# A change to a kernel

A Trainium2 kernel in raw Bass. Each change is traced through the code before it is run; then its result is given, and at the end why.

## The inputs

From the reference program:

~~~python
D_MODEL = 1024
BATCH = 1
SEQ = 1024
DEPTH = 1
DEC_BATCH = 8
DEC_SEQ = 8
PAST_LEN = 1024
PAGE_SIZE = 128
M_HEADS = 4
M_DK = 128
M_DV = 128
M_QK_WIDTH = M_HEADS * M_DK
M_WIDTH = M_HEADS * M_DV
MLSTM_CHUNK = 64
A_GROUPS = ((128, 1), (512, 4), (2048, 16))
A_HPG = 4
A_HD = 64
A_HEADS = len(A_GROUPS) * A_HPG
A_WIDTH = A_HEADS * A_HD
A_OUT_WIDTH = A_HPG * A_HD
A_BLOCK = 128
ROPE_THETA = 10000.0
D_FF = 2816
EPS = 1e-6
COL_SIZES = (M_QK_WIDTH, M_QK_WIDTH, M_WIDTH, M_HEADS, M_HEADS, M_WIDTH,
             A_WIDTH, A_WIDTH, A_WIDTH, D_MODEL, D_MODEL)
D_IN = sum(COL_SIZES)
kernel_name = "mlstm_dilated_swa_gated_macaron_step"
F32 = jnp.float32
_drawn_inputs = setup_inputs
def setup_inputs(seed: int = 0) -> dict:
    key = jax.random.key(seed)
    ks = jax.random.split(key, 32)
    def nrm(k, shape, scale):
        return jax.random.normal(k, shape, F32) * scale
    def gain(k, shape):
        return 1.0 + 0.02 * jax.random.normal(k, shape, F32)
    win_shape = lambda w: (DEPTH, DEC_BATCH, min(w, PAST_LEN), 2, A_HPG, A_HD)
    return {
        "x_prompt": nrm(ks[0], (BATCH, SEQ, D_MODEL), 1.0),
        "x_sample": nrm(ks[1], (DEC_BATCH, DEC_SEQ, D_MODEL), 1.0),
        "state_mlstm_C": nrm(ks[2], (DEPTH, DEC_BATCH, M_HEADS, M_DV, M_DK), 0.5),
        "state_mlstm_n": nrm(ks[3], (DEPTH, DEC_BATCH, M_HEADS, M_DK), 0.5),
        "state_mlstm_m": nrm(ks[4], (DEPTH, DEC_BATCH, M_HEADS), 1.0),
        "cache_win128_kv": nrm(ks[5], win_shape(A_GROUPS[0][0]), 1.0),
        "cache_win512_kv": nrm(ks[6], win_shape(A_GROUPS[1][0]), 1.0),
        "cache_win2048_kv": nrm(ks[7], win_shape(A_GROUPS[2][0]), 1.0),
        "g_ffn1": gain(ks[8], (DEPTH, D_MODEL)),
        "w1_gate": nrm(ks[9], (DEPTH, D_MODEL, D_FF), D_MODEL ** -0.5),
        "w1_up": nrm(ks[10], (DEPTH, D_MODEL, D_FF), D_MODEL ** -0.5),
        "w1_down": nrm(ks[11], (DEPTH, D_FF, D_MODEL), D_FF ** -0.5),
        "g_mix": gain(ks[12], (DEPTH, D_MODEL)),
        "w_in": nrm(ks[13], (DEPTH, D_MODEL, D_IN), D_MODEL ** -0.5),
        "b_igate": nrm(ks[14], (DEPTH, M_HEADS), 0.1),
        "b_fgate": 3.0 + 3.0 * jax.random.uniform(ks[15], (DEPTH, M_HEADS), F32),
        "g_mhead": gain(ks[16], (DEPTH, M_WIDTH)),
        "w_up_m": nrm(ks[17], (DEPTH, M_WIDTH, D_MODEL), M_WIDTH ** -0.5),
        "w_up_a": nrm(ks[18], (DEPTH, A_OUT_WIDTH, D_MODEL), A_OUT_WIDTH ** -0.5),
        "w_out": nrm(ks[19], (DEPTH, D_MODEL, D_MODEL), D_MODEL ** -0.5),
        "g_ffn2": gain(ks[20], (DEPTH, D_MODEL)),
        "w2_gate": nrm(ks[21], (DEPTH, D_MODEL, D_FF), D_MODEL ** -0.5),
        "w2_up": nrm(ks[22], (DEPTH, D_MODEL, D_FF), D_MODEL ** -0.5),
        "w2_down": nrm(ks[23], (DEPTH, D_FF, D_MODEL), D_FF ** -0.5),
        "g_final": gain(ks[24], (D_MODEL,)),
    }
def setup_inputs(seed=0):
    import zlib
    import numpy as np
    out = dict(_drawn_inputs(seed))
    spreads = {}
    factors = {'g_ffn1': 4.366,
     'g_mhead': 48.738,
     'g_ffn2': 7.614,
     'g_final': 8.134,
     'cache_win128_kv': 8.0,
     'cache_win512_kv': 8.0,
     'cache_win2048_kv': 8.0,
     'w_up_a': 4.216}
    for name, (base, spread) in spreads.items():
        noise = np.random.default_rng([zlib.crc32(name.encode()), seed]).standard_normal(out[name].shape)
        drawn = base * np.exp(spread * noise) if base else spread * noise
        out[name] = jnp.asarray(drawn.astype(out[name].dtype))
    for name, factor in factors.items():
        out[name] = (out[name] * factor).astype(out[name].dtype)
    return out
~~~

## The kernel

This version passes the check below. Parts that the changes do not touch are left out, as marked.

~~~python
from contextlib import ExitStack
import numpy as np
import concourse.bass as bass
from concourse import mybir
F32 = mybir.dt.float32
F32R = mybir.dt.float32r
BF16 = mybir.dt.bfloat16
ALU = mybir.AluOpType
ACT = mybir.ActivationFunctionType
AX = mybir.AxisListType
P = 128
D = 1024
KT = D // P
SEQ, NB, T = 1024, 8, 8
SAMP = NB * T
TOK = SEQ + SAMP
F = 2816
FFN_ITERS = F // (2 * P)
CHUNKS = ((0, 384), (384, 384), (768, TOK - 768))
NC = len(CHUNKS)
H = 4
DK = 128
HD = 64
# ... lines 24 to 35 left out
PU_F = 6 * FFN_ITERS
PU_UP = PU_F + 20 * NC
PU_FFN2 = PU_UP + KT * NC
AU_IF = 24 * FFN_ITERS
AU_V = AU_IF + NC
AU_OUT = AU_V + 5 * 9
AU_FFN2 = AU_OUT + KT * NC
# ... lines 43 to 48 stand in the diff
PAIRS_BEFORE = (0, PU_F, PU_FFN2, PU_FFN2 + 6 * FFN_ITERS)
C_ONES, C_ID, C_G, C_GM, C_EPS, C_ONE, C_BI, C_BF, C_MS, C_N = 0, 128, 256, 288, 292, 293, 294, 295, 296, 297
M_CAUSAL, M_SAMPLE, M_BLOCK, M_N = 0, 128, 192, 200
A_BAND, A_PAIR, A_ID, A_SAMP, A_N = 0, 256, 384, 512, 512 + 1176
SROW = H * T
KEYS_S = 128 + 512 + 512 + 24
SC_WIDTH = (152, 512, 512)
SC_KEY = (0, 152, 664)
# ... lines 57 to 63 left out
UNITS = attention_units()
NU = len(UNITS)
# ... lines 66 to 69 left out
def program(nc, stream, xT, cols, masks, amasks, cos_t, sin_t, state_in, m_in, kc_in, vc_in,
            y_out, c_out, m_out, cs_out, ms_out, kr_out, va_out):
    dram = lambda name, shape: nc.dram_tensor(name, shape, F32).ap()
    zqko = dram("zqko", (12, P, TOK))
    zgate = dram("zgate", (16, P, TOK))
    qr = dram("qr", (G, 2, P, TOK))
    x_kept = dram("x_kept", (P, KT, TOK))
# ... lines 77 to 79 left out
    rows = dram("rows", (3, H, TOK))
    mix = dram("mix", (6, P, TOK))
    o_att = dram("o_att", (SEQ, G, H, HD + 2))
    ctx = ExitStack()
    with ctx:
        at = [16512]
        def place(name, shape, dt=F32, offset=None):
            size = int(np.prod(shape[1:])) * (2 if dt == BF16 else 4)
            size = -(-size // 32) * 32
            o = at[0] if offset is None else offset
            t = nc.alloc_sbuf_tensor_at(name, shape, dt, offset=o)
            if offset is None:
                at[0] += size
            return t
        def overlay(base):
            o = [base]
            def put(name, shape, dt=F32):
                t = place(name, shape, dt, o[0])
                o[0] += -(-int(np.prod(shape[1:])) * (2 if dt == BF16 else 4) // 32) * 32
                assert o[0] <= 229344, (name, o[0])
                return t
            return put
# ... lines 102 to 113 left out
        TEMP = at[0]
        put = overlay(TEMP)
# ... lines 116 to 118 left out
        put = overlay(TEMP)
        stage = put("stage", [P, 2, 2, 384])
        svm = put("svm", [P, 2, 2, DK + 1])
        sva = put("sva", [P, 2, H, HD + 1])
        at[0] = TEMP + 10496
# ... lines 124 to 129 stand in the diff
        W32 = P + T
        zi = put("zi", [32, W32])
        zf = put("zf", [32, W32])
        gna = put("gna", [32, W32])
# ... lines 134 to 138 left out
        lrow = put("lrow", [1, 2, 32])
# ... lines 140 to 145 stand in the diff
            for t, name in ((qT, "qT"), (kT, "kT"), (nM, "nM"), (nm, "nm"), (Wd, "Wd"), (qw, "qw")):
                t.append(put(f"{name}{s}", [P, TOK]))
            v1.append(put(f"v1_{s}", [P, 9, DK + 1]))
            for t, name in ((hn, "hn"), (oT, "oT")):
                t.append(put(f"{name}{s}", [P, TOK]))
            Cs.append(put(f"Cs{s}", [P, NB, DK + 1]))
        ss = put("ss", [P, TOK])
        Cp = put("Cp", [P, 2, DK + 1])
        kw = put("kw", [P, 2, DK])
# ... lines 155 to 164 stand in the diff
        qn = put("qn", [P, SAMP])
        put = overlay(16512)
        aqk = put("aqk", [HD, 2, 2, H, SEQ])
        aq, ak = aqk[:, :, 0], aqk[:, :, 1]
        av = put("av", [P, 2, NBLK, H * (HD + 1)])
        ap_ = put("ap_", [P, 2, 512])
# ... lines 171 to 178 stand in the diff
        sqs = put("sqs", [P, G, 2, SAMP])
        sks = put("sks", [P, G, 2, SAMP])
        vnw = put("vnw", [G * T, NB, H * (HD + 1)])
# ... lines 182 to 185 left out
        put = overlay(16512)
# ... lines 187 to 195 left out
        oacc = put("oacc", [P, 2, H, HD + 1])
# ... lines 197 to 207 stand in the diff
        acc_free = sem("acc_free")
        acc_full = sem("acc_full")
        acthi_done = sem("acthi_done")
        amb_ready = sem("amb_ready")
        arg_ready = sem("arg_ready")
        as_full = sem("as_full")
        att_const = sem("att_const")
# ... lines 215 to 217 left out
        c_out_ = [sem(f"c_out_{i}") for i in range(2)]
# ... lines 219 to 225 left out
        exp_ready = sem("exp_ready")
        gM_ready = sem("gM_ready")
        gate_full = sem("gate_full")
# ... lines 229 to 235 left out
        head_done = sem("head_done")
# ... lines 237 to 243 stand in the diff
        hn_ready = sem("hn_ready")
# ... lines 245 to 248 left out
        kw_ready = sem("kw_ready")
        mg_hid = sem("mg_hid")
        mg_ready = sem("mg_ready")
        mix_const = sem("mix_const")
# ... lines 253 to 256 left out
        mx_hid = sem("mx_hid")
        mx_in = [sem(f"mx_in{i}") for i in range(4)]
        mx_ready = sem("mx_ready")
# ... lines 260 to 266 left out
        p_ready = sem("p_ready")
        pair_free = sem("pair_free")
        pm_ready = sem("pm_ready")
        pt_full = sem("pt_full")
        pt_ready = sem("pt_ready")
# ... lines 272 to 274 left out
        rs_read = sem("rs_read")
# ... lines 276 to 288 left out
        soT_ready = sem("soT_ready")
# ... lines 290 to 298 left out
        ss_full = sem("ss_full")
        st_full = sem("st_full")
        std_ready = sem("std_ready")
        stored = [sem(f"stored{i}") for i in range(2)]
# ... lines 303 to 306 left out
        up_full = sem("up_full")
# ... lines 308 to 320 left out
        def _(sp):
# ... lines 322 to 347 left out
            def load_keys(g):
                s = g % 2
                for half in range(2):
                    for dst, src in ((aq, qr), (ak, kr_out)):
                        sp.dma_start(dst[32 * half:32 * half + 32, s],
                                     src[g, half, :, 0:SEQ].rearrange("(h p) t -> p h t", h=H)).then_inc(att_in[s], 16)
            sp.wait_ge(x_saved, 48)
            sp.wait_ge(h_ready, 48)
            sp.wait_ge(stored[0], 16 * 18)
            sp.wait_ge(stored[1], 16 * 18)
            load_keys(0)
            sp.wait_ge(up_full, PU_UP)
            sp.wait_ge(stored[0], 16 * 30)
            sp.wait_ge(stored[1], 16 * 30)
# ... lines 362 to 374 stand in the diff
                                 (kT[s][:], zqko[4 + h]), (qT[s][:], zqko[h]),
                                 (nm[s][:], rows[1, h].unsqueeze(0).to_broadcast([P, TOK])),
                                 (v1[s][:, 0:8], vm[0:SEQ, h].rearrange("(n p) e -> p n e", p=P)),
                                 (v1[s][0:SAMP, 8], vm[SEQ:TOK, h])):
# ... lines 379 to 383 left out
            def load_values(g):
                s = g % 2
                if g == 0:
                    sp.dma_start(av[:, s], va_out[0:SEQ, g].rearrange("(n p) e -> p n e", p=P)).then_inc(att_in[s], 16)
                elif g == 1:
                    v = va_out[0:SEQ, g].rearrange("(q p r) e -> r p q e", p=P, r=4)
                    for r in range(4):
                        sp.dma_start(av[:, s, 2 * r:2 * r + 2], v[r]).then_inc(att_in[s], 16)
# ... lines 392 to 398 stand in the diff
            load_values(1)
            load_head(1)
            load_late(1)
            last_of = [max(u for u, x_ in enumerate(UNITS) if x_[0] == g) for g in range(G)]
            def store_outputs(u):
                g, blk, h0, nh, nk = UNITS[u]
# ... lines 405 to 437 left out
            for w in range(9 * H):
# ... lines 439 to 451 left out
                if h > 0 and c == 6:
# ... lines 453 to 457 left out
                    else:
                        sp.wait_ge(cs_outd, 16 * h)
                        sp.dma_start(smk[:], amasks[0:SROW, A_SAMP:A_N]).then_inc(s_const, 16)
# ... lines 461 to 465 left out
            sp.dma_start(mix[H - 1], ss[:]).then_inc(hm_out, 16)
            sp.wait_ge(hm_out, 16 * H)
            sp.wait_ge(cs_outd, 16 * H)
# ... lines 469 to 474 stand in the diff
                    load_values_s(n)
# ... lines 476 to 478 left out
                if n >= 2:
                    sp.wait_ge(yT_ready, n - 1)
# ... lines 481 to 496 stand in the diff
            sp.wait_ge(soT_ready, NB)
            for h in range(H):
                sp.dma_start(mix[4 + h // 2, 64 * (h % 2):64 * (h % 2) + 64, SEQ:TOK],
                             soT[:, h].rearrange("d b t -> d (b t)")).then_inc(s_out, 16)
            sp.wait_ge(c_out_[0], 16 * 4)
            sp.wait_ge(c_out_[1], 16 * 4)
# ... lines 503 to 518 stand in the diff
                for j in range(3):
                    slab_behind(3 * i + j, j)
            for c in range(NC):
                a, w = CHUNKS[c]
# ... lines 523 to 540 left out
        def _(pe):
            ones = con[:, C_ONES:C_ONES + P]
            ident = con[:, C_ID:C_ID + P]
# ... lines 544 to 603 left out
            for s in range(5):
# ... lines 605 to 619 left out
                if s == 0:
                    for c, (a, w) in enumerate(CHUNKS):
                        v = if_unit(c)
                        pe.wait_ge(acc_free, v + 1)
                        products(bank(4 + v % 4, w), lambda k: (
                            whi[:, S_IF % 3, k * 256:k * 256 + P], wlo[:, S_IF % 3, k * 256:k * 256 + P],
                            h_hi[:, k, a:a + w], h_lo[:, k, a:a + w]), KT).then_inc(acc_full, 1)
            pe.wait_ge(std_ready, 6)
            with pe.Fori(0, 3) as i:
                for j in range(6):
                    pe.wait_ge(slab_ready, 6 * i + (S_F + j + 1))
                    for c in range(NC):
# ... lines 632 to 637 stand in the diff
                    pair_unit(j, c, PU_F + 54 + 3 * j + c, (3 * j + c) % 2)
                    if c == 0:
                        release(gate_full, PU_F + 54 + 3 * j + 1)
            release(up_full, PU_UP)
# ... lines 642 to 644 left out
            def scores(w):
# ... lines 646 to 649 left out
                if w == 0:
                    pe.wait_ge(pair_free, PU_UP + 2)
# ... lines 652 to 688 left out
            def states(w):
# ... lines 690 to 692 left out
                if c < 8:
# ... lines 694 to 696 left out
                    pe.matmul(ps[:, 3, 0:DK + 1], kw[:, w % 2, :], v1[s][:, c, :], start=True, stop=True).then_inc(cu_full, 1)
                else:
                    pe.wait_ge(cp_ready, 8 * h + 8)
                    for q in range(NB):
# ... lines 701 to 704 left out
                        pe.matmul(ps[:, 3 - q % 2, 0:DK + 1], kw[0:SAMP, w % 2, :], vex[:, q, :],
                                  start=True, stop=True).then_inc(su_full, 1)
# ... lines 707 to 716 stand in the diff
                if g == 1:
# ... lines 718 to 720 left out
            def att_scores(u):
                g, blk, h0, nh, nk = UNITS[u]
                s = g % 2
                if u == 0:
                    pe.wait_ge(amb_ready, 1)
                if u == 0 or UNITS[u - 1][0] != g:
                    pe.wait_ge(att_in[s], ATT_IN[g])
                if u >= 2:
                    pe.wait_ge(p_ready, u - 1)
# ... lines 730 to 744 left out
            def att_values(u):
                g, blk, h0, nh, nk = UNITS[u]
# ... lines 747 to 776 left out
            for c in range(NC):
                norm_head(H - 1, c)
            def s_scores(b):
# ... lines 780 to 786 stand in the diff
                pe.wait_ge(s_const, S_CONST)
                pe.wait_ge(s_in[b % 3], 16 * (b // 3 + 1))
                for i, wd in enumerate(SC_WIDTH):
# ... lines 790 to 799 left out
            def s_turn(b):
# ... lines 801 to 803 left out
                for i in range(9):
                    a = 0 if i == 0 else 152 + (i - 1) * P
# ... lines 806 to 811 stand in the diff
                    pe.wait_ge(so_ready, b)
# ... lines 813 to 815 left out
            def s_out_turn(b):
                pe.wait_ge(so_ready, b + 1)
                if b >= 1:
                    pe.wait_ge(soT_ready, b)
# ... lines 820 to 842 left out
            pe.wait_ge(soT_ready, NB)
            jm = [(S_UP + i) % 3 for i in range(3)]
            for c, (a, w) in enumerate(CHUNKS):
                pe.wait_ge(mx_ready, 6 * (c + 1))
                for d in range(KT):
                    unit = PU_UP + KT * c + d
                    par = d % 2
                    pe.wait_ge(pair_free, unit + 1)
                    for k0, nk, full, half in ((0, 4, gate_full, 0), (4, 2, up_full, 1)):
# ... lines 852 to 858 stand in the diff
                j = (S_OUT + s) % 3
                pe.wait_ge(slab_ready, S_OUT + s + 1)
                for c, (a, w) in enumerate(CHUNKS):
                    pe.wait_ge(pair_free, PU_UP + KT * (c + 1) + 2)
                    for dd in range(2):
                        v = AU_OUT + 6 * s + 2 * c + dd
                        pe.wait_ge(acc_free, v + 1)
                        products(bank(4 + v % 4, w), lambda k: (
                            whi[:, j, k * 256 + dd * P:k * 256 + (dd + 1) * P], wlo[:, j, k * 256 + dd * P:k * 256 + (dd + 1) * P],
                            h_hi[:, k, a:a + w], h_lo[:, k, a:a + w]), KT).then_inc(acc_full, 1)
# ... lines 869 to 875 left out
        def _(act):
            eps = con[:, C_EPS:C_EPS + 1]
# ... lines 878 to 908 left out
            def ffn(n):
                pu, fu = (0, 0) if n == 0 else (PU_FFN2, 6 * FFN_ITERS)
                with act.Fori(0, FFN_ITERS) as i:
                    for j in range(2):
                        for c, (a, w) in enumerate(CHUNKS):
                            k = 3 * j + c
                            par = k % 2
                            act.wait_ge(gate_full, 6 * i + (pu + k + 1))
                            act.activation(silu[:, par, 0:w], bank(2 * par, w), ACT.Silu).then_inc(silu_done, 1)
                            act.wait_ge(mul_done, 6 * i + (fu + k + 1))
                            act.activation(act_hi[:, j, a:a + w], bank(2 * par + 1, w), ACT.Copy).then_inc(acthi_done, 1)
# ... lines 920 to 924 left out
            norm(1, lambda c: act.wait_ge(acc_free, 4 + AU_IF - 16 + 8 * c))
# ... lines 926 to 931 stand in the diff
                    rws, tok = (slice(0, P), slice(t * P, (t + 1) * P)) if t < 8 else (slice(SAMP, P), slice(SEQ, TOK))
# ... lines 933 to 937 left out
                if s == 0:
                    for c, (a, w) in enumerate(CHUNKS):
                        act.wait_ge(if_staged, c + 1)
                        act.dma_start(zif[:, a:a + w], zif_s[:, c, 0:w]).then_inc(if_stored, 16)
# ... lines 942 to 949 left out
            def plain(u, kind, pair, c):
                a, w = CHUNKS[c]
                par = u % 2
                if u >= 2:
                    act.wait_ge(stored[par], 16 * (u // 2))
                for half, full in ((0, gate_full), (1, up_full)):
                    act.wait_ge(full, PU_F + u + 1)
                    ins = act.activation(stage[:, par, half, 0:w], bank(2 * par + half, w),
# ... lines 958 to 967 left out
            act.activation(gl[:], ge[:], ACT.Ln, bias=con[0:32, C_ONE:C_ONE + 1]).then_inc(gl_ready, 1)
# ... lines 969 to 972 left out
            act.dma_start(lastrow[0].unsqueeze(1), scan_b[:, 1, 191:192]).then_inc(grow_io, 16)
            act.dma_start(lastrow[1].unsqueeze(1), scan_g[:, 1, 191:192]).then_inc(grow_io, 16)
            act.wait_ge(grow_io, 32)
            act.dma_start(lrow[:], lastrow.unsqueeze(0)).then_inc(grow_io, 16)
            for j in range(6):
                for c, (a, w) in enumerate(CHUNKS):
                    u = 18 + 3 * j + c
                    act.wait_ge(rope_ready, 3 * j + c + 1)
# ... lines 981 to 991 stand in the diff
                    r = slice(8 * h, 8 * h + 8)
# ... lines 993 to 1025 stand in the diff
                if c < 8:
                    act.activation(kw[:, w % 2, :], ps[:, 0, 0:P], ACT.Copy,
                                   scale=ecol[:, h % 2, 2, c:c + 1]).then_inc(kw_ready, 1)
                else:
                    act.activation(kw[0:SAMP, w % 2, :], ps[0:SAMP, 0, 0:P], ACT.Copy).then_inc(kw_ready, 1)
            def head_squares(h):
# ... lines 1032 to 1034 left out
                act.activation(ss[:], hn[h % 2][:], ACT.Square).then_inc(sqh_ready, 1)
# ... lines 1036 to 1042 stand in the diff
            def att_exps(u):
                g, blk, h0, nh, nk = UNITS[u]
# ... lines 1045 to 1048 left out
                for i in range(nh):
                    ins = act.activation(ap_[:, u % 2, i * wd:(i + 1) * wd], ps[:, 4 + u % 2, i * wd:(i + 1) * wd], ACT.Exp,
                                         bias=amx[:, u % 4, i:i + 1])
                ins.then_inc(p_ready, 1)
            def att_copy(u):
# ... lines 1054 to 1056 left out
                act.activation(apt[:, u % 2, :], ps[:, 6, :], ACT.Copy).then_inc(pt_ready, 1)
# ... lines 1058 to 1063 stand in the diff
                    keys(w + 1)
                if w < NU:
                    att_copy(w)
                if w + 1 < NU:
# ... lines 1068 to 1073 left out
                    exps(h + 1)
# ... lines 1075 to 1080 stand in the diff
                    act.wait_ge(st_full, b - 1)
                for i, wd in enumerate(SC_WIDTH):
                    ins = act.activation(spx[:, b % 2, SC_KEY[i]:SC_KEY[i] + wd], ps[0:SROW, i, 0:wd], ACT.Exp,
                                         bias=smx[:, b % 2, 3:4])
# ... lines 1085 to 1101 stand in the diff
            act.wait_ge(ms_stored, 16)
        @block.vector
        def _(dve):
            steps = [0]
            def link(ins):
                steps[0] += 1
                ins.then_inc(dve_step, 1)
                dve.wait_ge(dve_step, steps[0])
            dve.sem_inc(acc_free, 4)
            dve.sem_inc(pair_free, 2)
# ... lines 1112 to 1114 left out
            def norm(n, x_done):
                gains = con[:, C_G + 8 * n:C_G + 8 * n + 8]
                def scaled(c, k):
# ... lines 1118 to 1129 left out
                    ins = dve.scalar_tensor_tensor(htmp[:, q % 2, 0:w], x[:, k, a:a + w], gains[:, k:k + 1],
# ... lines 1131 to 1147 left out
            def ffn(n, norm_step):
# ... lines 1149 to 1155 left out
                def activations(i):
                    for j in range(2):
                        for c, (a, w) in enumerate(CHUNKS):
                            k = 3 * j + c
                            par = k % 2
# ... lines 1161 to 1237 left out
            for j in range(6):
                for c, (a, w) in enumerate(CHUNKS):
# ... lines 1240 to 1242 left out
                    A, B = bank(2 * par, w), bank(2 * par + 1, w)
# ... lines 1244 to 1255 left out
            for c in range(NBLK):
                link(dve.tensor_tensor(mtmp[:, c, :], mrow[:, :, c], lr[:, 1, :, c], ALU.max))
                ins = dve.tensor_tensor(mrow[:, :, c + 1], mtmp[:, c, :], lr[:, 0, :, c], ALU.add)
# ... lines 1259 to 1267 left out
            def args(h):
                s = h % 2
                dve.wait_ge(head_in[s], HEAD_IN * (h // 2 + 1))
                blocks = lambda t: t[:, 0:SEQ].rearrange("p (c t) -> p c t", t=P)
                samples = lambda t: t[:, SEQ:TOK].rearrange("p (b t) -> p b t", t=T)
                nMp, nMs = blocks(nM[s][:]), samples(nM[s][:])
                for c in range(NBLK):
                    dve.scalar_tensor_tensor(Wd[s][:, c * P:(c + 1) * P], nMp[:, c, :], gcol[:, c, h:h + 1],
                                             msk[:, M_CAUSAL:M_CAUSAL + P], ALU.add, ALU.add)
                dve.scalar_tensor_tensor(Wd[s][0:SAMP, SEQ:TOK], nM[s][0:SAMP, SEQ:TOK], gcol[0:SAMP, 8, h:h + 1],
                                         msk[0:SAMP, M_SAMPLE:M_SAMPLE + SAMP], ALU.add, ALU.add)
                dve.tensor_tensor(blocks(qw[s][:]), nMp, mpb[:, h, :].unsqueeze(2).to_broadcast([P, 8, P]), ALU.add)
                dve.tensor_tensor(samples(qw[s][:]), nMs, msb[:, h, :].unsqueeze(2).to_broadcast([P, 8, T]), ALU.add)
                dve.tensor_tensor(ecol[:, s, 0, :], mpb[:, h, :], nMp[:, :, P - 1], ALU.add)
                dve.tensor_tensor(ecol[:, s, 1, :], msb[:, h, :], nMs[:, :, T - 1], ALU.add)
                dve.tensor_tensor(ecol[:, s, 2, :], gcol[:, 0:8, h], nMp[:, :, P - 1], ALU.add)
                link(dve.tensor_tensor(own[:, s, :], nMs[0:SAMP, :, T - 1], msk[0:SAMP, M_BLOCK:M_BLOCK + NB], ALU.mult))
                link(dve.tensor_reduce(wsc[:, s, 0:1], own[:, s, :], AX.X, ALU.add))
                dve.tensor_tensor(wsc[:, s, 1:2], wsc[:, s, 0:1], gcol[0:SAMP, 8, h:h + 1], ALU.add).then_inc(arg_ready, 1)
            def queries(h):
                s = h % 2
                dve.wait_ge(exp_ready, h + 1)
                dve.tensor_tensor(qw[s][:], qT[s][:], qw[s][:], ALU.mult).then_inc(qw_ready, 1)
            def sample_parts(h):
# ... lines 1292 to 1298 left out
                for b in range(NB):
                    ins = dve.tensor_scalar(vex[:, b, :], v1[s][0:SAMP, 8, :], own[:, s, b:b + 1], None, ALU.mult)
                ins.then_inc(samp_ready, 1)
            def weights(w):
                h, c = divmod(w, 9)
# ... lines 1304 to 1310 stand in the diff
                                  ALU.mult).then_inc(pm_ready, 1)
# ... lines 1312 to 1345 left out
            def finish(h):
                dve.wait_ge(rs_ready, h + 1)
                link(dve.scalar_tensor_tensor(ss[:], hn[h % 2][:], con[:, C_GM + h:C_GM + h + 1], ss[:], ALU.mult, ALU.mult))
                dve.tensor_tensor(ss[:], ss[:], oT[h % 2][:], ALU.mult).then_inc(head_done, 1)
            def att_max(u):
                nh = UNITS[u][3]
                dve.wait_ge(as_full, u + 1)
                if u >= 4:
                    dve.wait_ge(o_ready, u - 3)
                dve.tensor_reduce(amx[:, u % 4, 0:nh], ps[:, 4 + u % 2, :].rearrange("p (h k) -> p h k", h=nh), AX.X, ALU.max,
                                  negate=True).then_inc(mx_full, 1)
            def att_out(u):
                nh = UNITS[u][3]
                dve.wait_ge(ov_full, u + 1)
                if u >= 2:
# ... lines 1361 to 1374 stand in the diff
                    weights(w + 1)
                if w + 1 < NU:
                    att_max(w + 1)
# ... lines 1378 to 1382 left out
                if c == 8:
                    sample_states(h)
                    if h + 1 < H:
                        queries(h + 1)
                if w < NU:
                    att_out(w)
                if c == 4 and h > 0:
# ... lines 1390 to 1396 stand in the diff
            for r in range(2):
                for p in range(2):
                    h, rw = 2 * p + r, slice(64 * r, 64 * r + 64)
# ... lines 1400 to 1405 stand in the diff
                for i, wd in enumerate(SC_WIDTH):
# ... lines 1407 to 1448 left out
            def c_out(n):
                s = n % 2
                dve.wait_ge(yt_full, n + 1)
                if n >= 2:
                    dve.wait_ge(c_out_[s], 16 * (n // 2))
# ... lines 1454 to 1456 left out
            for b in range(NB):
# ... lines 1458 to 1461 left out
                if b + 1 < NB:
                    group_weights(b + 1)
                    s_max(b + 1)
                if b > 0:
# ... lines 1466 to 1483 stand in the diff
                    dve.wait_ge(sg_in[n % 2], 16 * (n // 2 + 1))
                    dve.wait_ge(gate_full, PU_UP + n + 1)
# ... lines 1486 to 1488 left out
                    dve.wait_ge(up_full, PU_UP + n + 1)
                    dve.tensor_tensor(B, B, sgate[:, n % 2, 1, 0:w], ALU.mult).then_inc(sg_read, 1)
                    dve.wait_ge(sg_read, n + 1)
                    dve.tensor_tensor(B, B, mgt[:, 0:w], ALU.add).then_inc(mg_ready, 1)
# ... lines 1493 to 1500 stand in the diff
                        d = 2 * s + dd
                        dve.wait_ge(acc_full, v + 1)
                        dve.tensor_tensor(x[:, d, a:a + w], bank(4 + v % 4, w), x[:, d, a:a + w], ALU.add).then_inc(acc_free, 1)
# ... lines 1504 to 1507 left out
def constants():
    ident = np.eye(P, dtype=np.float32)
    t = np.arange(P)
    masks = np.zeros((P, M_N), np.float32)
# ... lines 1512 to 1529 left out
    half = HD // 2
# ... lines 1531 to 1534 left out
def kernel(x_prompt, x_sample, state_mlstm_C, state_mlstm_n, state_mlstm_m,
# ... lines 1536 to 1540 left out
    A = np.asarray
    f32 = np.float32
    ident, masks, am, cos_t, sin_t = constants()
# ... lines 1544 to 1587 left out
    m_in = np.ascontiguousarray(A(state_mlstm_m)[0].T)
# ... lines 1589 to 1597 left out
    ins = dict(stream=stream, xT=xT, cols=cols, masks=masks, amasks=am, cos_t=cos_t, sin_t=sin_t,
               state_in=state_in, m_in=m_in, kc_in=kc_in, vc_in=vc_in)
# ... lines 1600 to 1602 left out
    ins = {k: np.ascontiguousarray(v) for k, v in ins.items()}
    args = [nc.dram_tensor(k, v.shape, F32, kind="ExternalInput").ap() for k, v in ins.items()]
# ... lines 1605 to 1619 left out
~~~

## The check

Each version is built for the chip and then run in the instruction-level simulator with its race detector on. The run must end, and the outputs must be finite and agree with the reference within bounds. A version can fail by a data race, a semaphore race, a deadlock, NaN or inf, wrong values, a read of memory that it has not written, or a refusal by the build. The simulator fills memory that was never written with NaN and refuses most reads of bytes that still belong to an earlier tile. The race detector takes semaphore waits and drains, with what follows from them, as order. Queue order serves between TensorE's matmuls and transposes, except in the row-tile case below; on another engine it does not order a compute instruction's write after an earlier compute instruction's read, whatever the distance. It also counts as data races, when nothing orders them, two engines on one PSUM bank and 32-partition quadrant, reads included; two matmuls from different row tiles of one tiling mode into one bank and quadrant; and two Pool instructions in which different Q7 cores both read or both write the same 16 partitions, the cores being counted from each operand's start partition. A wait on an engine's compute instruction covers its earlier compute instructions. Most reads of SBUF or PSUM bytes last written under another tensor's name are refused, padding included.

## Change 1, to the kernel above

~~~diff
--- before.py
+++ after.py
@@ -43,6 +43,8 @@
 AU_END = AU_FFN2 + 24 * FFN_ITERS
 def v_unit(s, t):
     return AU_IF + 9 * s + t + (NC if s else 0)
+def sums_bank(h, c):
+    return 0 if h < H - 1 else 4 + c
 def if_unit(c):
     return AU_IF + 9 + c
 SUM_BANK = (0, 2, 3)
@@ -124,6 +126,13 @@
         silu = place("silu", [P, 2, 384])
         zif_s = place("zif_s", [8, NC, 384], F32, at[0] - 3072)
         assert at[0] <= 229344
+        at[0] = TEMP + 10496 + 3072
+        msk = place("msk", [P, M_N])
+        gcol = place("gcol", [P, 9, H])
+        mpb = place("mpb", [P, H, 8])
+        msb = place("msb", [P, H, NB])
+        amb = place("amb", [P, 384], BF16)
+        assert at[0] <= 229344
         put = overlay(ACTS)
         cost = put("cost", [P, TOK])
         sint = put("sint", [P, TOK])
@@ -140,6 +149,7 @@
         mrow = put("mrow", [1, H, NBLK + 1])
         mtmp = put("mtmp", [1, NBLK, H])
         mcol = put("mcol", [32, 1])
+        amf = put("amf", [P, 384])
         put = overlay(MIX)
         qT, kT, nM, nm, v1, Wd, qw, hn, oT, Cs = ([] for _ in range(10))
         for s in range(2):
@@ -155,10 +165,6 @@
         Pm = put("Pm", [P, 2, P])
         vex = put("vex", [SAMP, NB, DK + 1])
         den = put("den", [P, P])
-        msk = put("msk", [P, M_N])
-        gcol = put("gcol", [P, 9, H])
-        mpb = put("mpb", [P, H, 8])
-        msb = put("msb", [P, H, NB])
         ecol = put("ecol", [P, 2, 3, 8])
         own = put("own", [SAMP, 2, 8])
         wsc = put("wsc", [SAMP, 2, 2])
@@ -171,8 +177,6 @@
         apt = put("apt", [P, 2, 512])
         ao = put("ao", [P, 2, H, HD + 2])
         amx = put("amx", [P, 4, 4])
-        amf = put("amf", [P, A_SAMP])
-        amb = put("amb", [P, 384], BF16)
         put = overlay(MIX)
         kc = [put("kc0", [P, 2, 1152])]
         vc = [put("vc0", [P, 9, H * (HD + 1)])]
@@ -197,11 +201,14 @@
         yat = put("yat", [P, 2, H * HD])
         yT = put("yT", [P, 2, 2, P])
         put = overlay(ACTS)
-        mx_hi = put("mx_hi", [P, 6, 384], F32R)
-        mx_lo = put("mx_lo", [P, 6, 384], F32R)
+        mx_hi = [put("mx_hi0", [P, 6, 384], F32R)]
+        mx_lo = [put("mx_lo0", [P, 6, 384], F32R)]
         mxin = put("mxin", [P, 4, 384])
         sgate = put("sgate", [P, 2, 2, 384])
         mgt = put("mgt", [P, 384])
+        put = overlay(16512)
+        mx_hi.append(put("mx_hi1", [P, 6, 384], F32R))
+        mx_lo.append(put("mx_lo1", [P, 6, 384], F32R))
         ps = nc.alloc_psum_tensor("ps", [P, 8, 512], F32)
         bank = lambda b, w: ps[:, b, 0:w]
         sem = lambda name: ctx.enter_context(nc.semaphore(name))
@@ -237,7 +244,11 @@
         head_in = [sem(f"head_in{i}") for i in range(2)]
         late_in = [sem(f"late_in{i}") for i in range(2)]
         x_saved = sem("x_saved")
+        gt_full = sem("gt_full")
+        gcol_ready = sem("gcol_ready")
+        wd_ready = sem("wd_ready")
         x_back = sem("x_back")
+        x_back2 = sem("x_back2")
         hhi_ready = sem("hhi_ready")
         hi_split = sem("hi_split")
         hm_out = sem("hm_out")
@@ -362,13 +373,7 @@
             sp.wait_ge(v_stored[0], 16 * 23)
             sp.wait_ge(v_stored[1], 16 * 22)
             sp.wait_ge(grows_out, 16 * (1 + 24))
-            sp.dma_start(msk[:], masks).then_inc(mix_const, 16)
-            for h in range(H):
-                sp.dma_start(gcol[:, 0:8, h], rows[2, h, 0:SEQ].rearrange("(n p) -> p n", p=P),
-                             allow_slow_non_contiguous=True).then_inc(mix_const, 16)
             sp.dma_start(gcol[0:SAMP, 8, :], rows[2, :, SEQ:TOK].rearrange("h p -> p h"), allow_slow_non_contiguous=True).then_inc(mix_const, 16)
-            sp.dma_start(mpb[:], m_out[:, 0:8].unsqueeze(0).to_broadcast([P, H, 8])).then_inc(mix_const, 16)
-            sp.dma_start(msb[:], m_in.unsqueeze(0).to_broadcast([P, H, NB])).then_inc(mix_const, 16)
             def load_head(h):
                 s = h % 2
                 for dst, src in ((nM[s][:], rows[0, h].unsqueeze(0).to_broadcast([P, TOK])),
@@ -392,7 +397,6 @@
                 else:
                     sp.dma_start(av[:, s], va_out[0:SEQ, g].rearrange("(i u) e -> i u e", u=8)).then_inc(att_in[s], 16)
             load_head(0)
-            sp.dma_start(amf[:], amasks[:, 0:A_SAMP]).then_inc(att_const, 16)
             load_values(0)
             load_late(0)
             load_keys(1)
@@ -469,6 +473,12 @@
             sp.wait_ge(cp_out, 16 * H)
             for s in range(2):
                 sp.wait_ge(o_stored[s], 16 * len(UNITS[s::2]))
+            def load_branch(c, k):
+                a, w = CHUNKS[c]
+                n = 6 * c + k
+                if n >= 4:
+                    sp.wait_ge(mx_ready, n - 3)
+                sp.dma_start(mxin[:, n % 4, 0:w], mix[k, :, a:a + w]).then_inc(mx_in[n % 4], 16)
             for n in range(NB):
                 if n > 0:
                     load_keys_s(n)
@@ -481,16 +491,13 @@
                     sp.dma_start(mix[4:6, :, (n - 2) * P:(n - 1) * P].rearrange("j p t -> p j t"),
                                  yT[:, n % 2]).then_inc(c_out_[n % 2], 16)
                     slab_behind(S_UP + n - 2, (S_UP + n - 2) % 3)
-            def load_branches(c):
-                a, w = CHUNKS[c]
-                for k in range(6):
-                    n = 6 * c + k
-                    if n >= 4:
-                        sp.wait_ge(mx_ready, n - 3)
-                    sp.dma_start(mxin[:, n % 4, 0:w], mix[k, :, a:a + w]).then_inc(mx_in[n % 4], 16)
-            sp.wait_ge(c_out_[0], 16 * 3)
-            sp.wait_ge(c_out_[1], 16 * 3)
-            load_branches(0)
+                if n == 5:
+                    sp.wait_ge(c_out_[0], 16 * 2)
+                    sp.wait_ge(c_out_[1], 16 * 2)
+                    for k in range(4):
+                        load_branch(0, k)
+            load_branch(0, 4)
+            load_branch(0, 5)
             for n in range(NBLK - 2, NBLK):
                 sp.wait_ge(yT_ready, n + 1)
                 sp.dma_start(mix[4:6, :, n * P:(n + 1) * P].rearrange("j p t -> p j t"), yT[:, n % 2]).then_inc(c_out_[n % 2], 16)
@@ -503,16 +510,18 @@
             sp.wait_ge(s_out, 16 * H)
             for c in range(NC):
                 a, w = CHUNKS[c]
-                if c > 0:
-                    load_branches(c)
                 for d in range(KT):
                     n = KT * c + d
                     if n >= 2:
                         sp.wait_ge(sg_read, n - 1)
                     sp.dma_start(sgate[:, n % 2, :, 0:w],
                                  zgate.rearrange("(j d) p t -> d p j t", j=2)[d, :, :, a:a + w]).then_inc(sg_in[n % 2], 16)
-                    if n == 2:
-                        sp.dma_start(x[:], x_kept).then_inc(x_back, 16)
+                    if c + 1 < NC and d >= 2:
+                        load_branch(c + 1, d - 2)
+                    if n == KT * 2 + 2:
+                        sp.wait_ge(up_full, PU_UP + KT * 2)
+                        sp.dma_start(x[:, 0:2], x_kept[:, 0:2]).then_inc(x_back, 16)
+                        sp.dma_start(x[:, 2:KT], x_kept[:, 2:KT]).then_inc(x_back2, 16)
             for s in range(S_UP + 6, 3 * (-(-(S_UP + 6) // 3))):
                 slab_behind(s, s % 3)
             with sp.Fori(-(-(S_UP + 6) // 3), SLABS // 3) as i:
@@ -632,6 +641,8 @@
                         pair_unit(j % 3, c, 18 * i + (PU_F + 3 * j + c), (3 * j + c) % 2)
                         if c == 0:
                             release(gate_full, 18 * i + (PU_F + 3 * j + 1))
+            pe.wait_ge(gM_ready, 1)
+            pe.transpose(ps[:, 4, 0:32], gna[:, 0:P], ident[0:32, 0:32]).then_inc(gt_full, 1)
             for j in range(2):
                 pe.wait_ge(slab_ready, S_F + 18 + j + 1)
                 for c in range(NC):
@@ -707,10 +718,12 @@
             def norm_head(h, c):
                 a, w = CHUNKS[c]
                 pe.wait_ge(sqh_ready, h + 1)
-                pe.wait_ge(kw_ready, min(9 * (h + 1) + c + 3, 9 * H))
-                if h == H - 1 and c > 0:
-                    pe.wait_ge(rs_read, 3 * h + c)
-                pe.matmul(bank(0, w), ones, ss[:, a:a + w], start=True, stop=True).then_inc(ss_full, 1)
+                if h < H - 1:
+                    pe.wait_ge(kw_ready, 9 * (h + 1) + c + 3)
+                else:
+                    pe.wait_ge(p_ready, NU)
+                    pe.wait_ge(pt_ready, NU)
+                pe.matmul(bank(sums_bank(h, c), w), ones, ss[:, a:a + w], start=True, stop=True).then_inc(ss_full, 1)
             def tokens(t, g, blk, n=1):
                 if g == 0:
                     return t[:, blk * P:(blk + n) * P]
@@ -780,7 +793,7 @@
                 if b == 0:
                     pe.wait_ge(sqb_ready, 1)
                     pe.wait_ge(o_ready, NU)
-                    pe.wait_ge(rs_read, 3 * H)
+                    pe.wait_ge(kw_ready, 9 * H)
                     pe.wait_ge(cs_ready, NB * H)
                 else:
                     pe.wait_ge(sp_ready, b)
@@ -806,6 +819,8 @@
                     pe.transpose(ps[:, 3, i * SROW:(i + 1) * SROW], spx[:, b % 2, a:a + P], ident[0:SROW, 0:SROW])
                 pe.transpose(ps[0:G * T, 3, 9 * SROW:10 * SROW], spx[:, b % 2, 128:152], ident[0:SROW, 0:SROW]).then_inc(st_full, 1)
             def s_values(b):
+                if b == 0:
+                    pe.wait_ge(rs_read, 3 * H)
                 pe.wait_ge(spt_ready, b + 1)
                 pe.wait_ge(sv_in[b % 2], 16 * (b // 2 + 1))
                 if b >= 1:
@@ -852,7 +867,7 @@
                         products(bank(2 * par + half, w), lambda k: (
                             whi[:, jm[(k0 + k) // 2], (k % 2) * D + d * P:(k % 2) * D + (d + 1) * P],
                             wlo[:, jm[(k0 + k) // 2], (k % 2) * D + d * P:(k % 2) * D + (d + 1) * P],
-                            mx_hi[:, k0 + k, 0:w], mx_lo[:, k0 + k, 0:w]), nk).then_inc(full, 1)
+                            mx_hi[c % 2][:, k0 + k, 0:w], mx_lo[c % 2][:, k0 + k, 0:w]), nk).then_inc(full, 1)
             pe.wait_ge(up_full, PU_FFN2)
             pe.sem_inc(slab_free, 3)
             for s in range(4):
@@ -926,6 +941,9 @@
             act.wait_ge(acc_free, 4 + AU_IF)
             act.dma_start(cost[:], cos_t).then_inc(tab_in, 16)
             act.dma_start(sint[:], sin_t).then_inc(tab_in, 16)
+            act.dma_start(msk[:], masks).then_inc(mix_const, 16)
+            act.dma_start(msb[:], m_in.unsqueeze(0).to_broadcast([P, H, NB])).then_inc(mix_const, 16)
+            act.dma_start(amf[:], amasks[:, 0:384]).then_inc(att_const, 16)
             for s in range(5):
                 for t in range(9):
                     n = 9 * s + t
@@ -981,11 +999,28 @@
                     act.sem_inc(pair_free, 1)
                     dst = (qr if j < 3 else kr_out)[j % 3]
                     store(u, dst[:, :, a:a + w].rearrange("s p t -> p s t"))
+            def gate_unit(i, j, c):
+                a, w = CHUNKS[c]
+                k = 3 * j + c
+                par = k % 2
+                act.wait_ge(stored[par], 48 * i + 16 * (18 + k // 2))
+                for half, full in ((0, gate_full), (1, up_full)):
+                    act.wait_ge(full, 6 * i + (PU_F + 36 + k + 1))
+                    ins = act.activation(stage[:, par, half, 0:w], bank(2 * par + half, w), ACT.Sigmoid)
+                ins.then_inc(pair_free, 1)
+                act.wait_ge(pair_free, 6 * i + (2 + PU_F + 36 + k + 1))
+                act.dma_start(zgate.rearrange("(i j s) p t -> i j p s t", j=2, s=2)[i, j, :, :, a:a + w],
+                              stage[:, par, :, 0:w]).then_inc(stored[par], 16)
+            gate_unit(0, 0, 0)
             act.wait_ge(mrow_ready, 1)
             act.dma_start(m_out.unsqueeze(0), mrow[:]).then_inc(grows_out, 16)
+            gate_unit(0, 0, 1)
             act.wait_ge(grows_out, 16)
             for h in range(H):
                 act.dma_start(mcol[8 * h:8 * h + 8, :], m_out[h, 0:8].unsqueeze(1)).then_inc(grow_io, 16)
+            act.dma_start(mpb[:], m_out[:, 0:8].unsqueeze(0).to_broadcast([P, H, 8])).then_inc(mix_const, 16)
+            gate_unit(0, 0, 2)
+            gate_unit(0, 1, 0)
             act.wait_ge(gM_ready, 1)
             for n, t in enumerate((ge, gl, gna)):
                 for h in range(H):
@@ -993,33 +1028,30 @@
                     act.dma_start(rows[n, h, 0:SEQ].rearrange("(c t) -> c t", t=P), t[r, 0:P]).then_inc(grows_out, 16)
                     act.dma_start(rows[n, h, SEQ:TOK].rearrange("(b t) -> b t", t=T), t[r, P:W32]).then_inc(grows_out, 16)
             act.dma_start(ms_out, gmn[:, P + T - 1:P + T]).then_inc(ms_stored, 16)
-            with act.Fori(0, 4) as i:
+            gate_unit(0, 1, 1)
+            gate_unit(0, 1, 2)
+            with act.Fori(1, 4) as i:
                 for j in range(2):
-                    for c, (a, w) in enumerate(CHUNKS):
-                        k = 3 * j + c
-                        par = k % 2
-                        act.wait_ge(stored[par], 48 * i + 16 * (18 + k // 2))
-                        for half, full in ((0, gate_full), (1, up_full)):
-                            act.wait_ge(full, 6 * i + (PU_F + 36 + k + 1))
-                            ins = act.activation(stage[:, par, half, 0:w], bank(2 * par + half, w), ACT.Sigmoid)
-                        ins.then_inc(pair_free, 1)
-                        act.wait_ge(pair_free, 6 * i + (2 + PU_F + 36 + k + 1))
-                        act.dma_start(zgate.rearrange("(i j s) p t -> i j p s t", j=2, s=2)[i, j, :, :, a:a + w],
-                                      stage[:, par, :, 0:w]).then_inc(stored[par], 16)
+                    for c in range(NC):
+                        gate_unit(i, j, c)
             def exps(h):
                 s = h % 2
                 act.wait_ge(arg_ready, h + 1)
+                act.activation(ecol[:, s], ecol[:, s], ACT.Exp)
                 act.activation(Wd[s][:, 0:SEQ], Wd[s][:, 0:SEQ], ACT.Exp)
-                act.activation(Wd[s][0:SAMP, SEQ:TOK], Wd[s][0:SAMP, SEQ:TOK], ACT.Exp)
-                act.activation(qw[s][:], qw[s][:], ACT.Exp)
-                act.activation(ecol[:, s], ecol[:, s], ACT.Exp)
+                act.activation(Wd[s][0:SAMP, SEQ:TOK], Wd[s][0:SAMP, SEQ:TOK], ACT.Exp).then_inc(wd_ready, 1)
+                if h > 0:
+                    late_exps(h)
+            def late_exps(h):
+                s = h % 2
+                act.activation(nm[s][:], nm[s][:], ACT.Exp)
                 act.activation(wsc[:, s, 1:2], wsc[:, s, 1:2], ACT.Exp)
-                act.activation(nm[s][:], nm[s][:], ACT.Exp).then_inc(exp_ready, 1)
+                act.activation(qw[s][:], qw[s][:], ACT.Exp).then_inc(exp_ready, 1)
             def keys(w):
                 h, c = divmod(w, 9)
                 act.wait_ge(ts_full, w + 1)
                 if c == 0:
-                    act.wait_ge(exp_ready, h + 1)
+                    act.wait_ge(wd_ready, h + 1)
                 if w >= 2:
                     act.wait_ge(cu_full, 8 * ((w - 2) // 9) + min((w - 2) % 9 + 1, 8))
                     act.wait_ge(su_full, 8 * ((w - 1) // 9))
@@ -1036,7 +1068,7 @@
             def head_scale(h, c):
                 a, w = CHUNKS[c]
                 act.wait_ge(ss_full, 3 * h + c + 1)
-                act.activation(ss[:, a:a + w], bank(0, w), ACT.Ln, bias=eps, scale=1.0 / DK).then_inc(rs_read, 1)
+                act.activation(ss[:, a:a + w], bank(sums_bank(h, c), w), ACT.Ln, bias=eps, scale=1.0 / DK).then_inc(rs_read, 1)
                 if c == 2:
                     act.wait_ge(rs_read, 3 * h + 3)
                     act.activation(ss[:], ss[:], ACT.Exp, scale=-0.5).then_inc(rs_ready, 1)
@@ -1058,6 +1090,7 @@
             exps(0)
             keys(0)
             att_exps(0)
+            late_exps(0)
             for w in range(9 * H):
                 h, c = divmod(w, 9)
                 if w + 1 < 9 * H:
@@ -1075,6 +1108,11 @@
             head_squares(H - 1)
             for c in range(NC):
                 head_scale(H - 1, c)
+            def branch_high(c, k):
+                n = 6 * c + k
+                w = CHUNKS[c][1]
+                act.wait_ge(mx_in[n % 4], 16 * (n // 4 + 1))
+                act.activation(mx_hi[c % 2][:, k, 0:w], mxin[:, n % 4, 0:w], ACT.Copy).then_inc(mx_hid, 1)
             for b in range(NB):
                 act.wait_ge(smx_ready, b + 1)
                 if b >= 2:
@@ -1085,17 +1123,18 @@
                 ins.then_inc(sp_ready, 1)
                 act.wait_ge(ocw_ready, b + 1)
                 act.activation(ocw[:, b % 2], ocw[:, b % 2], ACT.Exp).then_inc(oce_ready, 1)
+            for k in range(6):
+                branch_high(0, k)
+            act.wait_ge(soT_ready, NB)
+            act.wait_ge(c_out_[0], 16 * 4)
+            act.wait_ge(c_out_[1], 16 * 4)
             for c, (a, w) in enumerate(CHUNKS):
-                if c > 0:
-                    act.wait_ge(up_full, PU_UP + KT * c)
-                for k in range(6):
-                    n = 6 * c + k
-                    act.wait_ge(mx_in[n % 4], 16 * (n // 4 + 1))
-                    act.activation(mx_hi[:, k, 0:w], mxin[:, n % 4, 0:w], ACT.Copy).then_inc(mx_hid, 1)
                 for d in range(KT):
                     n = KT * c + d
                     act.wait_ge(mg_ready, n + 1)
                     act.activation(h_hi[:, d, a:a + w], bank(2 * (d % 2) + 1, w), ACT.Copy).then_inc(mg_hid, 1)
+                    if c + 1 < NC and d >= 2:
+                        branch_high(c + 1, d - 2)
             norm(2, lambda c: act.wait_ge(acc_free, 4 + AU_OUT + 18 + 2 * (c + 1)))
             ffn(1)
             norm(3, lambda c: act.wait_ge(acc_free, 4 + AU_END - 16 + 8 * c))
@@ -1304,7 +1343,7 @@
                 n = P if c < 8 else SAMP
                 dve.wait_ge(ts_full, w + 1)
                 if c == 0:
-                    dve.wait_ge(exp_ready, h + 1)
+                    dve.wait_ge(wd_ready, h + 1)
                 if w >= 2:
                     dve.wait_ge(nd_full, w - 1)
                 dve.tensor_tensor(Pm[0:n, w % 2, 0:n], ps[0:n, 1, 0:n], Wd[h % 2][0:n, c * P:c * P + n],
@@ -1361,14 +1400,18 @@
                     dve.wait_ge(o_stored[u % 2], 16 * (u // 2))
                 dve.tensor_copy(ao[:, u % 2, 0:nh, 0:HD + 1], ps[:, 7, 0:nh * (HD + 1)].rearrange("p (h e) -> p h e", h=nh))
                 dve.tensor_copy(ao[:, u % 2, 0:nh, HD + 1], amx[:, u % 4, 0:nh]).then_inc(o_ready, 1)
-            dve.wait_ge(mix_const, 16 * 8)
-            args(0)
-            queries(0)
+            dve.wait_ge(gt_full, 1)
+            dve.tensor_copy(gcol[:, 0:8, :].rearrange("p c h -> p h c"),
+                            ps[:, 4, 0:32].rearrange("p (h c) -> p h c", h=H)).then_inc(gcol_ready, 1)
+            dve.wait_ge(gcol_ready, 1)
             dve.wait_ge(att_const, 16)
             dve.wait_ge(idb_ready, 1)
-            dve.tensor_copy(amb[:], amf[:, 0:384]).then_inc(amb_ready, 1)
+            dve.tensor_copy(amb[:], amf[:]).then_inc(amb_ready, 1)
+            dve.wait_ge(mix_const, 16 * 4)
+            args(0)
+            att_max(0)
             weights(0)
-            att_max(0)
+            queries(0)
             for w in range(9 * H):
                 h, c = divmod(w, 9)
                 if w + 1 < 9 * H:
@@ -1390,7 +1433,6 @@
                     finish(h - 1)
                 if c == 5 and h + 1 < H:
                     args(h + 1)
-            finish(H - 1)
             dve.wait_ge(s_const, S_CONST)
             dve.tensor_copy(smb[:], smk[:])
             link(dve.memset(sqb[:], 0.0))
@@ -1400,6 +1442,7 @@
                     ins = dve.tensor_copy(sqb[rw, :, p, :, T * h:T * h + T],
                                           sqs[rw, :, p, :].rearrange("d g (b t) -> d g b t", t=T))
             ins.then_inc(sqb_ready, 1)
+            finish(H - 1)
             def s_max(b):
                 s = b % 2
                 dve.wait_ge(ss2_full, b + 1)
@@ -1466,18 +1509,16 @@
                     s_out(b - 1)
                 c_out(b)
             s_outputs(NB - 1)
-            def branch_lows(c):
-                a, w = CHUNKS[c]
-                for k in range(6):
-                    n = 6 * c + k
-                    dve.wait_ge(mx_hid, n + 1)
-                    dve.tensor_tensor(mx_lo[:, k, 0:w], mxin[:, n % 4, 0:w], mx_hi[:, k, 0:w].bitcast(F32),
-                                      ALU.subtract).then_inc(mx_ready, 1)
-            branch_lows(0)
+            def branch_low(c, k):
+                n = 6 * c + k
+                w = CHUNKS[c][1]
+                dve.wait_ge(mx_hid, n + 1)
+                dve.tensor_tensor(mx_lo[c % 2][:, k, 0:w], mxin[:, n % 4, 0:w], mx_hi[c % 2][:, k, 0:w].bitcast(F32),
+                                  ALU.subtract).then_inc(mx_ready, 1)
+            for k in range(6):
+                branch_low(0, k)
             s_out(NB - 1)
             for c, (a, w) in enumerate(CHUNKS):
-                if c > 0:
-                    branch_lows(c)
                 for d in range(KT):
                     n = KT * c + d
                     A, B = bank(2 * (d % 2), w), bank(2 * (d % 2) + 1, w)
@@ -1493,8 +1534,10 @@
                     dve.wait_ge(mg_hid, n + 1)
                     dve.tensor_tensor(h_lo[:, d, a:a + w], B, h_hi[:, d, a:a + w].bitcast(F32),
                                       ALU.subtract).then_inc(pair_free, 1)
-            dve.wait_ge(x_back, 16)
+                    if c + 1 < NC and d >= 2:
+                        branch_low(c + 1, d - 2)
             for s in range(4):
+                dve.wait_ge(x_back2 if s else x_back, 16)
                 for c, (a, w) in enumerate(CHUNKS):
                     for dd in range(2):
                         v = AU_OUT + 6 * s + 2 * c + dd
~~~

### Trace

Step 1. Hunks, in order.
- `sums_bank(h, c)`: PSUM bank 0, or 4 + c for the last head.
- SBUF: `msk`, `gcol`, `mpb`, `msb`, `amb` move to `TEMP + 10496 + 3072`; `amf` shrinks to 384 columns in the ACTS overlay; `mx_hi`/`mx_lo` become two buffers, the second at 16512.
- New semaphores: `gt_full`, `gcol_ready`, `wd_ready`, `x_back2`.
- SP: most `mix_const` loads and the `amf` load leave; branch loads are interleaved; `x` returns in two parts.
- PE: transpose of `gna` into bank 4; new waits in `norm_head`, `s_scores`, `s_values`.
- ACT: `msk`, `msb`, `amf` loaded early, `mpb` after `m_out`; gate units peeled; exps reordered; `branch_high`.
- DVE: `gcol` from PSUM; args, weights, queries reordered; `finish(H - 1)` moved; `branch_low`.

Step 2. Placement near `TEMP`. `at[0] = TEMP + 10496`, then `silu` is [P, 2, 384] fp32, 3072 bytes, leaving `at[0] = TEMP + 13568`. Next is `zif_s = place("zif_s", [8, NC, 384], F32, at[0] - 3072)`. It starts at TEMP + 10496 and has 3 * 384 * 4 = 4608 bytes, so it ends at TEMP + 15104. An explicit offset does not advance `at[0]`.
The new line sets `at[0]` to TEMP + 13568 again. `msk` (200 * 4 = 800) takes 13568 to 14368, `gcol` (144, padded to 160) to 14528, `mpb` (128) to 14656, `msb` (128) to 14784, and `amb` (768) to 15552, all relative to TEMP.
Question: does the tail of `zif_s` meet these? `zif_s[:, 2]` begins 2 * 384 * 4 = 3072 bytes in, exactly at 13568. Chunk 2 has w = 1088 - 768 = 320, hence bytes 13568 to 14848 of partitions 0 to 7. This covers all of `msk`, `gcol`, `mpb` and `msb` there, and 64 bytes of `amb`. The overlap in space is real; only time could separate the uses.

Step 3. Times of those uses. ACT issues, before `for s in range(5)`, `act.dma_start(msk[:], masks).then_inc(mix_const, 16)` and the same for `msb`. The if-gate staging comes afterwards: under `if s == 0`, PE makes the `if_unit(c)` products, another engine stages them, and ACT does `act.wait_ge(if_staged, c + 1)` and `act.dma_start(zif[:, a:a + w], zif_s[:, c, 0:w])`. The staging instruction itself is in left-out lines, but it must write `zif_s[:, 2, 0:320]`, which that DMA stores.
Is the `msk` DMA finished by then? Its only completion signal is `mix_const`. The printed wait is `dve.wait_ge(mix_const, 16 * 4)`, before `args(0)`. Four increments are `msk`, `msb`, `mpb` and the sample part of `gcol`, and `mpb` is loaded only after `mrow_ready` and `grows_out`, long after staging. That wait cannot precede the staging.
Could `tab_in` order it? It counts only `cost` and `sint`; the Trainium skill's DMA page says two DMAs through one engine or queue are not ordered, and only the full completion count shows data landed. So no printed wait orders the DMA writes of `msk` and `msb` with the staging write to partitions 0 to 7: likely a write-write race, whichever lands first.

Step 4. Consequence if the DMA lands first. Staging then overwrites `msk` rows 0 to 7, and `args(0)` reads `msk[:, M_CAUSAL...]` from bytes last written as `zif_s`, a refused read later on. If the DMA lands between staging and its store, the gate values are damaged. Both come after the two writes themselves.

Step 5. The `gna` transpose. [32, 128] by a 32 x 32 identity gives [128, 32] in bank 4, column 8h + c, since the rows are `slice(8 * h, 8 * h + 8)`. The copy rearranges `(h c)` into `gcol[:, c, h]`, as `args` reads it. Bank 4's next use, `att_scores(0)`, waits on `amb_ready`, which follows `dve.wait_ge(gcol_ready, 1)`. Earlier accumulation readers on DVE lie before the instruction that raises `gM_ready`, which carries the final gate result; the full chain is partly left out. A later overwrite of `gna` from SP is behind `sp.wait_ge(up_full, PU_UP)`, a PE increment after the transpose. Nothing is found in the printed lines.

Step 6. Gate units. Peeled trips i = 0 run six units with k = 0..5; the loop continues from 1 to 3. `stored[par]` counts 16 * (18 + k // 2) at i = 0 and 48 more a trip, three stores per parity. The counts hold. `mpb` waits for `grows_out` 16, which is the `m_out` store.

Step 7. Exps. `wd_ready` follows the `ecol` and both `Wd` activations, which suffices for `keys` and `weights`. `late_exps` increments `exp_ready` last, after `nm` and `wsc`, and `queries(0)` waits for it. On ACT, `late_exps(0)` follows `keys(0)` and `att_exps(0)`. The latter needs `att_max(0)`, which DVE issues before `weights(0)` and `queries(0)`. No cycle shows.

Step 8. `norm_head` for the last head uses banks 4, 5 and 6. `p_ready` at NU covers banks 4 and 5 (their maxima precede the exps), and `pt_ready` at NU covers the ACT read of bank 6. `head_scale` reads the matching bank, and `s_values(0)` waits for `rs_read` at 3 * H. On DVE, `finish(H - 1)` behind `sqb_ready` needs only `rs_ready`, whose PE products are issued before `s_scores(0)`, so this also closes.

Step 9. Branch pipeline. At n = 5, stores 0 to 3 give each `c_out_` 32, enough for tokens 0 to 383 of chunk 0. With c = 0, d = 2, `load_branch(1, 0)` has n = 6 and needs `mx_ready` 3, already passed. At d = 6, n = 10 needs 7, made by `branch_low(1, 0)` at merge d = 2, whose `sgate` is already loaded. The `x` return waits for `up_full` at PU_UP + 16, after PE's reads of `mx_hi[1]` for chunk 1. Early reuse of ACTS bytes by `mxin` rests partly on left-out placements.

Step 10. Weighing. The overlap of `msk` and `msb` with `zif_s[:, 2]` follows from printed sizes alone, and no printed wait can order the early DMA with the staging write. If it is a race, it arises early and on every schedule. The refused read of `msk` (step 4) is second. The forecast is a data race in SBUF between the constant loads and the staged gate rows.

Verdict before the run: it fails with a data race (chance of passing: 5 in 100).

### Result

The version read memory that it had not written, or went out of bounds.

~~~text
RuntimeError: Attempt to read data for sbuf tensor msk_67 (id: 24) accessed memory that's potentially conflicting with
  - zif_s_66 (line 92, 
~~~

## Trying a fix

Steps 2 to 4 found this: msk_67 (id 24) is the `msk` that `args(0)` reads, and zif_s_66, allocated through line 92, owns its low partitions. The message is cut there. Repair: load `msk` and `msb` after staging; moving them upward needs unprinted space.

~~~diff
--- before.py
+++ after.py
@@ -942,6 +942,4 @@
             act.dma_start(cost[:], cos_t).then_inc(tab_in, 16)
             act.dma_start(sint[:], sin_t).then_inc(tab_in, 16)
-            act.dma_start(msk[:], masks).then_inc(mix_const, 16)
-            act.dma_start(msb[:], m_in.unsqueeze(0).to_broadcast([P, H, NB])).then_inc(mix_const, 16)
             act.dma_start(amf[:], amasks[:, 0:384]).then_inc(att_const, 16)
             for s in range(5):
@@ -1019,4 +1017,6 @@
             for h in range(H):
                 act.dma_start(mcol[8 * h:8 * h + 8, :], m_out[h, 0:8].unsqueeze(1)).then_inc(grow_io, 16)
+            act.dma_start(msk[:], masks).then_inc(mix_const, 16)
+            act.dma_start(msb[:], m_in.unsqueeze(0).to_broadcast([P, H, NB])).then_inc(mix_const, 16)
             act.dma_start(mpb[:], m_out[:, 0:8].unsqueeze(0).to_broadcast([P, H, 8])).then_inc(mix_const, 16)
             gate_unit(0, 0, 2)
~~~

Both loads now follow `mrow_ready`, whose input gates likely come from the completed `zif` stores, so their writes come last on the shared bytes. The four increments of `mix_const` stay, before the same wait for 64, and no address moves. Risks are the left-out part of that gate chain, and a second fault hidden so far, for instance in the early `amf` load or the early `mxin` reuse of ACTS. A pass is more likely than not. Chance of passing: 66 in 100.

The patched version failed with a data race.

~~~text
RaceCondition: Single-core race (core 0)
WRITE(Cs1_106) without proper synchronization with prior op READ(amf_86) which is DVE instruction #716, but this WRITE is only synchronized with DVE instructions through #714. The current op is SDMA packets on HWDGE queue of SP (qSPDynamicHW) engines 0,1,2,3,4,5,6,7,8,9,10,11,12,13,14,15 (#94 on engine 0).
Prior Instruction I-10815 : DVE TensorCopy wait:S[idb_ready]>=1 out=[dt.bfloat16@amb_71_set:[[384, 128], [1, 384]]] in=[dt.float32@amf_86_set:[[384, 128], [1, 384]]]  update:S[amb_ready]++1
Current Instruction I-284 :  SP DMACopy out=[dt.float32@Cs1_106_set:[[1032, 128], [1, 1032]]] in=[dt.float32@state_in_set+132096:[[1032, 128], [1, 1032]]] queue=qSPDynamicHW mode=Copy oob_is_err=True cce_op=AluOpType.bypass single_packet=False ant_dge_precooked=True  update:S[late_in1]+=16
~~~

### A second try, on top of the first

The first fault is gone: no refusal of `msk` remains, and a fault that it hid now shows. SDMA packets of SP instruction I-284, out Cs1_106 with update late_in1, race with DVE instruction #716, I-10815, the copy from `amf` to `amb`. SP is ordered only after DVE #714. The change moved `amf` into the ACTS overlay, where it meets `Cs[1]` of the MIX overlay. DVE reads it late, behind `gt_full`, `att_const` and `idb_ready`, while SP runs on to `load_late(1)` with no wait for that read; the change's line `amf = put("amf", [P, 384])` set this off. A repair has to order the load after the copy. `amb_ready` is the copy's own increment, so SP waits for 1 just before `load_late(1)`. The loads before it stay free, and moving `amf` would need space that no printed line proves.

~~~diff
--- before.py
+++ after.py
@@ -403,4 +403,5 @@
             load_values(1)
             load_head(1)
+            sp.wait_ge(amb_ready, 1)
             load_late(1)
             last_of = [max(u for u, x_ in enumerate(UNITS) if x_[0] == g) for g in range(G)]
~~~

The wait for `amb_ready` puts the `Cs[1]` write after the `amf` read. SP has already passed `up_full` at PU_UP, so `gt_full` needs nothing more from SP, and `att_const` comes from ACT; the copy also precedes `args(0)`, so no cycle shows, though the producer of `idb_ready` is left out. Later writers of `ss` follow DVE work behind the copy. The remaining risk is another hidden overlap, such as the `mxin` reuse at n = 5. A pass is likelier than not. Chance of passing: 70 in 100.

The patched version passed the check.

The run confirms the two patches together, on the simulator; the patched version was not run on a chip. Together they cure both faults: `msk` and `msb` are loaded after staging, and `load_late(1)` waits for the read of `amf`. Given up are the early issue of these two loads and the overlap of `load_late(1)` with that copy. The first forecast guessed at the left-out gate chain. `zif_s` still outgrows the 3072 bytes that its placement counts, so the order alone protects the shared bytes.

## Why change 1 failed

An explicit offset reserves nothing, so tensors placed behind `silu` may share bytes with the tail of `zif_s`. The check then refuses a read of bytes last written under the other name, and a load issued ahead of the staging is normally the earlier write. In the passing kernel `msk` stood in the `MIX` overlay and was loaded only after the gate rows were out; the printed lines place no tensor directly behind `silu`.

The second fault follows another rule: a write over bytes that another engine reads needs a wait that covers the read. Before the change `amf` lay in the attention overlay at 16512, away from `MIX`. Putting it in `ACTS` brought it under a later SP load, and none of SP's waits covered the copy to `amb`.

By the code a chip would be harmed by the first fault too (not run): gate values would stand in eight mask rows or, if the load landed between the staging and the store, mask values among the gates.

The trace in hindsight. Steps 2 and 3 found the overlap and its arithmetic holds on recount. The error is in step 3: the first run reports no race between the two writes. Step 4 foresaw this very refusal, "a refused read later on", yet set it behind the race because its instructions come later, and step 10 expected the race "on every schedule". It was assumed, unchecked, that nothing orders the pair. The `msk` load is issued ahead of the products that staging must await, so it normally lands first, and with no race reported between the two writes the first read of `msk` must then be refused. If it landed between the staging and the store, the store of `zif_s` would read `msk` bytes instead and be refused; only a load that landed after that store would leave both reads unrefused.

No step asked whether SP's later loads could reach `amf` before DVE copies it. The run of the first try reported exactly that race, and the patched version adds a wait for it.

The lack of order claimed in step 3 was read off the printed lines; the first run reports no race there, and neither the staging line nor the waits before it are printed, so a left-out wait likely orders the pair. That the patched loads come after the staging and its store rests on left-out lines of the gate chain; only the passing run bears it out.

To carry over. When tiles are placed after an explicit-offset tensor that did not advance the allocator, add up that tensor's own end. Where a constant is loaded before the other tensor's write and read after it, expect the refused read, or a race instead if nothing orders the two writes. When a tensor moves to another overlay, look for every other tensor on its new bytes and for the waits that order the accesses, above all the one that covers its last read before a later write.
